# A change to a kernel

A Trainium2 kernel in Tile. Each change is traced through the code before it is run; then its result is given, and at the end why.

## The inputs

From the reference program:

~~~python
D_MODEL = 1024
BATCH = 1
SEQ = 512
DEPTH = 2
GLA_HEADS = 4
GLA_DK = 64
GLA_DV = 128
GLA_RANK = 16
GLA_TAU = 16.0
GLA_CHUNK = 64
DIFF_HEADS = 4
DIFF_DH = 64
DIFF_DV = 2 * DIFF_DH
Q_BLOCK = 128
A_QK = GLA_HEADS * GLA_DK
A_V = GLA_HEADS * GLA_DV
B_QK = DIFF_HEADS * 2 * DIFF_DH
B_V = DIFF_HEADS * DIFF_DV
EVEN_IN = 2 * A_QK + 2 * A_V + GLA_RANK + 2 * B_QK + B_V
EVEN_MIX = A_V + B_V
DIL_PATTERNS = ((128, 1), (512, 4), (2048, 16))
DIL_GROUPS = 3
DIL_HEADS = 4
DIL_DH = 128
ODD_IN = DIL_GROUPS * 3 * DIL_HEADS * DIL_DH
ODD_MIX = DIL_HEADS * DIL_DH
D_FF = 2816
CONV_W = 3
EPS = 1e-6
N_EVEN = (DEPTH + 1) // 2
N_ODD = DEPTH // 2
kernel_name = "hybrid_gla_diffattn_dilated_convffn"
_drawn_inputs = setup_inputs
def setup_inputs(seed: int = 0) -> dict:
    key = jax.random.key(seed)
    ks = iter(jax.random.split(key, 32))
    nrm = lambda shape, scale: jax.random.normal(next(ks), shape, jnp.float32) * scale
    gain = lambda shape: 1.0 + nrm(shape, 0.02)
    return {
        "x": nrm((BATCH, SEQ, D_MODEL), 1.0),
        "norm_mix": gain((DEPTH, D_MODEL)),
        "norm_ffn": gain((DEPTH, D_MODEL)),
        "ev_w_in": nrm((N_EVEN, D_MODEL, EVEN_IN), D_MODEL ** -0.5),
        "ev_w_a2": nrm((N_EVEN, GLA_RANK, A_QK), GLA_RANK ** -0.5),
        "ev_b_a": nrm((N_EVEN, A_QK), 0.1),
        "ev_gla_gain": gain((N_EVEN, GLA_DV)),
        "ev_dq_gain": gain((N_EVEN, DIFF_DH)),
        "ev_dk_gain": gain((N_EVEN, DIFF_DH)),
        "ev_lq1": nrm((N_EVEN, DIFF_DH), 0.1),
        "ev_lk1": nrm((N_EVEN, DIFF_DH), 0.1),
        "ev_lq2": nrm((N_EVEN, DIFF_DH), 0.1),
        "ev_lk2": nrm((N_EVEN, DIFF_DH), 0.1),
        "ev_diff_gain": gain((N_EVEN, DIFF_DV)),
        "ev_w_out": nrm((N_EVEN, EVEN_MIX, D_MODEL), EVEN_MIX ** -0.5),
        "od_w_in": nrm((N_ODD, D_MODEL, ODD_IN), D_MODEL ** -0.5),
        "od_q_gain": gain((N_ODD, DIL_DH)),
        "od_k_gain": gain((N_ODD, DIL_DH)),
        "od_w_out": nrm((N_ODD, ODD_MIX, D_MODEL), ODD_MIX ** -0.5),
        "ffn_w_up": nrm((DEPTH, D_MODEL, 2 * D_FF), D_MODEL ** -0.5),
        "ffn_conv_w": nrm((DEPTH, CONV_W, 1, 2 * D_FF), CONV_W ** -0.5),
        "ffn_conv_b": nrm((DEPTH, 2 * D_FF), 0.01),
        "ffn_w_down": nrm((DEPTH, D_FF, D_MODEL), D_FF ** -0.5),
    }
def setup_inputs(seed=0):
    import zlib
    import numpy as np
    out = dict(_drawn_inputs(seed))
    spreads = {}
    factors = {'norm_ffn': 3.058,
     'ev_b_a': 3.018,
     'ev_gla_gain': 6.433,
     'ev_dq_gain': 4.656,
     'ev_dk_gain': 5.064,
     'ev_lq1': 6.298,
     'ev_lk1': 8.0,
     'ev_diff_gain': 4.884,
     'od_q_gain': 8.0,
     'od_k_gain': 8.0,
     'ffn_conv_b': 6.316,
     'ev_lq2': 8.0,
     'ev_lk2': 8.0}
    for name, (base, spread) in spreads.items():
        noise = np.random.default_rng([zlib.crc32(name.encode()), seed]).standard_normal(out[name].shape)
        drawn = base * np.exp(spread * noise) if base else spread * noise
        out[name] = __import__('jax').numpy.asarray(drawn.astype(out[name].dtype))
    for name, factor in factors.items():
        out[name] = (out[name] * factor).astype(out[name].dtype)
    return out
~~~

## The kernel

This version passes the check below. Parts that the changes do not touch are left out, as marked.

~~~python
import heapq
from contextlib import ExitStack
import numpy as np
import concourse.bass as bass
import concourse.tile as tile
from concourse import mybir
from concourse._compat import with_exitstack
F32 = mybir.dt.float32
F32R = mybir.dt.float32r
BF16 = mybir.dt.bfloat16
I32 = mybir.dt.int32
AF = mybir.ActivationFunctionType
ALU = mybir.AluOpType
AX = mybir.AxisListType
PSUM = bass.MemoryType.PSUM
P = 128
S = 512
D = 1024
DC = D // P
NT = S // P
DFF = 2816
NF = DFF // P
EPS = 1e-6
NEG = -1e30
C_ID, C_E0, C_E1, C_B, C_SU, C_LT, C_SM = (i * P for i in range(7))
C_MC = C_SM + 8
C_MB = C_MC + P
C_MD = C_MB + P
C_N = C_MD + P
def constants():
    i = np.arange(P)
    col, row = i[None, :], i[:, None]
    same = (row // 64) == (col // 64)
    c = np.zeros((P, C_N), np.float32)
    c[:, C_ID:C_ID + P] = np.eye(P)
    c[:, C_E0:C_E0 + P] = np.where((col < 64) & (row <= col), -1 / 16, 0)
    c[:, C_E1:C_E1 + P] = np.where(col < 64, np.where((row > col) & (row < 64), 1 / 16, 0),
                                   np.where((row >= 64) & (row <= col), -1 / 16, 0))
    c[:, C_B:C_B + P] = np.where(same & (row <= col), 1 / 16, 0)
    c[:, C_SU:C_SU + P] = np.where(row > col, 1 / 16, 0)
    c[:, C_MC:C_MC + P] = np.where(col > row, NEG, 0)
    c[:, C_MB:C_MB + P] = np.where(col < row, NEG, 0)
    c[:, C_MD:C_MD + P] = np.where((row % 4 == col % 4) & (col <= row), 0, NEG)
    c[:, C_LT:C_LT + P] = np.where(row <= col, 1, 0)
    c[:, C_SM + 0] = 1 / 16
    c[:, C_SM + 1] = np.where(i < 64, 1 / 16, 0)
    c[:, C_SM + 2] = np.where(i < 64, 1, 0)
    c[:, C_SM + 3] = np.where(i < 64, 0.125, 0)
    c[:, C_SM + 4] = np.where(i < 64, 0, 0.125)
    c[:, C_SM + 5] = 1.0
    c[:, C_SM + 6] = EPS
    return c
@with_exitstack
def trunk_kernel(ctx: ExitStack, tc: tile.TileContext, x, norm_mix, norm_ffn, ev_w_in, ev_w_a2, ev_b_a,
                 ev_gla_gain, ev_dq_gain, ev_dk_gain, ev_lq1, ev_lk1, ev_lq2, ev_lk2, ev_diff_gain, ev_w_out,
                 od_w_in, od_q_gain, od_k_gain, od_w_out, ffn_w_up, ffn_conv_w, ffn_conv_b, ffn_w_down,
                 consts, out):
    nc = tc.nc
    V, A, G, T = nc.vector, nc.scalar, nc.gpsimd, nc.tensor
    per = ctx.enter_context(tc.tile_pool(name="per", bufs=1))
    wp = ctx.enter_context(tc.tile_pool(name="wp", bufs=2))
    sm = ctx.enter_context(tc.tile_pool(name="sm", bufs=4))
    tmp = ctx.enter_context(tc.tile_pool(name="tmp", bufs=2))
    ps = ctx.enter_context(tc.tile_pool(name="ps", bufs=8, space=PSUM))
    dr = ctx.enter_context(tc.tile_pool(name="dr", bufs=1, space=bass.MemoryType.DRAM))
    ctx.enter_context(tc.manual_schedule(engines={T.engine}))
    def bank():
        return ps.tile([P, 512], F32, name="bank")
    LN_EXP = "natural_log_exp_and_others"
    A.preload_act_table_set(LN_EXP)
    cst = per.tile([P, C_MC], F32, name="cst")
    A.dma_start(cst[:, C_ID:C_ID + P], consts[:, C_ID:C_ID + P])
    ident = cst[:, C_ID:C_ID + P]
    ones = cst[:, C_SM + 5:C_SM + 6]
    def con(c0, n=P):
        return cst[:, c0:c0 + n]
    SLAB = 1088
    slabs = []
    def add(src, a, b):
        slabs.append((src, a, b))
    def rows(w, r0, nk, c0, n):
        return w[r0:r0 + nk * P, c0:c0 + n].rearrange("(k p) n -> p k n", p=P)
    loaded = []
    def load_next():
        src, a, b = slabs[len(loaded)]
        n = a * b
        raw = wp.tile([P, SLAB], F32, name="raw", bufs=3)
        hi = wp.tile([P, SLAB], F32R, name="hi", bufs=3)
        lo = wp.tile([P, SLAB], F32R, name="lo", bufs=3)
        nc.sync.dma_start(raw[:, :n].rearrange("p (a b) -> p a b", a=a), src)
        for c0 in range(0, n, SLAB):
            c1 = min(n, c0 + SLAB)
            A.activation(hi[:, c0:c1], raw[:, c0:c1], AF.Copy)
            V.tensor_tensor(out=lo[:, c0:c1], in0=raw[:, c0:c1], in1=hi.bitcast(F32)[:, c0:c1], op=ALU.subtract)
        v = [t[:, :n].rearrange("p (a b) -> p a b", a=a) for t in (hi, lo)]
        loaded.append(v)
    used = [0]
    def slab():
        i = used[0]
        used[0] += 1
        while len(loaded) < min(i + 3, len(slabs)):
            load_next()
        return loaded[i]
    w0, w1 = ev_w_in[0], od_w_in[0]
    def add_tok(w, c0, n):
        for k0 in range(0, DC, 2):
            add(rows(w, k0 * P, 2, c0, n), 2, n) if n == 512 else None
        if n != 512:
            for k0 in (0, 4):
                add(rows(w, k0 * P, 4, c0, n), 4, n)
    for c0, n in ((2576, 512), (1552, 512), (2064, 512), (0, 512), (1280, 272), (512, 512), (1024, 256)):
        add_tok(w0, c0, n)
    for r0 in (512, 0):
        for c0 in range(0, D, 256):
            add(rows(ev_w_out[0], r0, 4, c0, 256), 4, 256)
    LEAD = 2
    GROUPS = ((0, 8), (8, 8), (16, 6))
    def add_ffn(i):
        for gi, (f0, n) in enumerate(GROUPS):
            for j in range(f0 + (gi > 0), f0 + n + (gi < 2)):
                for half in (0, DFF):
                    add(rows(ffn_w_up[i], 0, 8, half + j * P, P), 8, P)
            for c in range(DC):
                add(rows(ffn_w_down[i], f0 * P, n, c * P, P), n, P)
# ... lines 125 to 130 left out
    xT = per.tile([P, DC, S], F32, name="xT")
    hhi = per.tile([P, DC, S], F32R, name="hhi")
    hlo = per.tile([P, DC, S], F32R, name="hlo")
    def split(hi, lo, src, gain):
        if gain is None:
            A.activation(hi, src, AF.Copy)
            V.tensor_tensor(out=lo, in0=src, in1=hi.bitcast(F32), op=ALU.subtract)
        else:
            A.activation(hi, src, AF.Copy, scale=gain)
            V.scalar_tensor_tensor(out=lo, in0=src, scalar=gain, in1=hi.bitcast(F32), op0=ALU.mult, op1=ALU.subtract)
    def rsqrt(dst, ss, scale):
        shape = list(dst.shape)
        a = sm.tile(shape, F32, name=f"rs_a{shape[1]}")
        y = sm.tile(shape, F32, name=f"rs_y{shape[1]}")
        u = sm.tile(shape, F32, name=f"rs_u{shape[1]}")
        V.tensor_scalar(a, ss, scale, EPS, ALU.mult, ALU.add)
        A.activation(y, a, AF.Ln)
        A.activation(y, y, AF.Exp, scale=-0.5)
        V.tensor_tensor(out=u, in0=y, in1=y, op=ALU.mult)
        V.scalar_tensor_tensor(out=u, in0=u, scalar=-0.5, in1=a, op0=ALU.mult, op1=ALU.mult)
        V.scalar_tensor_tensor(out=dst, in0=u, scalar=1.5, in1=y, op0=ALU.add, op1=ALU.mult)
    def to_h(c, gain):
        split(hhi[:, c], hlo[:, c], xT[:, c], gain[:, c:c + 1])
    sqacc = [None]
    def sumsq(c, first):
        if first:
            sqacc[0] = per.tile([P, S], F32, name="sqacc", tag="row", bufs=1)
            A.activation(sqacc[0], xT[:, c], AF.Square)
        else:
            sq = tmp.tile([P, S], F32, name="sq")
            A.activation(sq, xT[:, c], AF.Square)
            V.tensor_tensor(out=sqacc[0], in0=sqacc[0], in1=sq, op=ALU.add)
    def rstd_of(cols):
        n = len(cols)
        pb = bank()
        for i, v in enumerate(cols):
            T.matmul(pb[:, i:i + 1], v, ones, start=(i == 0), stop=(i == n - 1))
        r = per.tile([P, n], F32, name=f"rstd{n}", bufs=2)
        rsqrt(r, pb[:, :n], 1.0 / D)
        return r
    def rstd_rows(r):
        pb = bank()
        for t in range(NT):
            T.matmul(pb[:, t * P:(t + 1) * P], r[:, t:t + 1].to_broadcast([P, P]), ident, start=(t == 0), stop=(t == NT - 1))
        bc = per.tile([P, S], F32, name="rstd_bc", tag="row", bufs=1)
        A.activation(bc, pb, AF.Copy)
        return bc
    prm = per.tile([P, 40], F32, name="prm")
# ... lines 179 to 184 left out
    conv = [per.tile([P, 4, 2 * NF], F32, name=f"conv{i}") for i in range(2)]
    lam = per.tile([P, 1], F32, name="lam")
    maskb = per.tile([P, 4, P], BF16, name="maskb")
    bident, b_mc, b_mb, b_md = (maskb[:, i] for i in range(4))
    rstd = per.tile([P, NT], F32, name="rstd4", bufs=2)
    now = [0.0]
    events = []
    count = [0]
    def at(delay, fn, tag):
        count[0] += 1
        heapq.heappush(events, (now[0] + delay, count[0], tag, fn))
    def fire():
        while events and events[0][0] <= now[0]:
            heapq.heappop(events)[3]()
    def pe(us):
        now[0] += us
    def run(steps):
        for us in steps:
            pe(us)
            fire()
    def drain(tag):
        while any(e[2] == tag for e in events):
            e = heapq.heappop(events)
            now[0] = max(now[0], e[0])
            e[3]()
    PASS = 0.216 / 512
    def tok_gemm(n, lhs, evict, before=None):
        ps = [bank() for _ in range(NT)]
        nsl = 4 if n == 512 else 2
        kper = DC // nsl
        for s in range(nsl):
            whi, wlo = slab()
            if before is not None:
                before(s)
            for t in range(NT):
                for k in range(kper):
                    kc = s * kper + k
                    for j, (a, b) in enumerate(((hhi, whi), (hhi, wlo), (hlo, whi))):
                        T.matmul(ps[t][:, :n], lhs(a[:, kc], t), b[:, k, :n],
                                 start=(kc == 0 and j == 0), stop=(kc == DC - 1 and j == 2))
                if s == nsl - 1:
                    evict(t, ps[t])
                yield 3 * kper * n * PASS
    def nat(v, t):
        return v[:, t * P:(t + 1) * P]
    def feat_gemm(nk, ncol, rhi, rlo, evict):
        whi, wlo = slab()
        for d in range(ncol // P):
            ps = bank()
            for k in range(nk):
                for j, (w, r) in enumerate(((whi, rhi), (wlo, rhi), (whi, rlo))):
                    T.matmul(ps, w[:, k, d * P:(d + 1) * P], r(k), start=(k == 0 and j == 0),
                             stop=(k == nk - 1 and j == 2))
            evict(d, ps)
            yield 3 * nk * 512 * PASS
    def add_x(d, ps):
        V.tensor_tensor(out=xT[:, d], in0=xT[:, d], in1=ps, op=ALU.add)
    def heads(v, n=4):
        return v.rearrange("p (h d) -> p h d", h=n)
    def norm_scale(src, nh, r=None):
        sq = tmp.tile([P, S], F32, name="sq")
# ... lines 246 to 249 left out
        ss = sm.tile([P, nh], F32, name=f"ss{nh}")
        V.tensor_reduce(out=ss, in_=heads(sq, nh), axis=AX.X, op=ALU.add)
        rr = sm.tile([P, nh], F32, name=f"rr{nh}")
# ... lines 253 to 256 left out
    def transposes(src):
        pt = bank()
        for h in range(4):
            T.transpose(pt[:, h * P:(h + 1) * P], src[:, h * P:(h + 1) * P], ident)
        pe(0.43)
        return heads(pt)
    def qk_evict(dst, gain, nh, r, tag, then=None):
        def f(t, ps):
            rr = norm_scale(ps, nh, r(t))
            qn = tmp.tile([P, S], F32, name="qn", bufs=3)
            V.tensor_tensor(out=heads(qn, nh), in0=heads(ps, nh),
                            in1=rr.unsqueeze(2).to_broadcast([P, nh, 512 // nh]), op=ALU.mult)
            def tr():
                pt = transposes(qn)
                if gain is None:
                    A.activation(dst[:, :, t * P:(t + 1) * P], pt, AF.Copy)
                else:
                    A.activation(dst[:, :, t * P:(t + 1) * P], pt, AF.Copy, scale=gain)
                if then is not None:
                    then(t)
            at(6.5 + t, tr, tag)
        return f
    def scaled(dst, r, c0=0, n=512, then=None):
        def f(t, ps):
            A.activation(dst[:, t, c0:c0 + n], ps[:, :n], AF.Copy, scale=r(t))
            if then is not None:
                then(t)
        return f
    def r0(t):
        return rstd[:, t:t + 1]
    with tc.tile_pool(name="m0", bufs=1) as m0, tc.tile_pool(name="t0", bufs=2) as t0:
        def t8(name, dt=F32):
            return m0.tile([P, 4, 512], dt, name=name, tag="t8", bufs=8)
        def t2(shape, name):
            return t0.tile(shape, F32, name=name, tag="t2", bufs=8)
        xh = [t8(f"xh{i}") for i in range(2)]
        xv = x[0].rearrange("(t p) d -> p t d", p=P)
        rowsa = t2([16, P], "rowsa")
        A.dma_start(rowsa, norm_mix.rearrange("l (c p) -> (l c) p", p=P))
        for i in range(4):
            nc.sync.dma_start(xh[i // 2][:, :, i % 2 * 256:i % 2 * 256 + 256], xv[:, :, i * 256:(i + 1) * 256])
            if i < 3:
                load_next()
        rb, mk, lqk = t2([P, P], "rb"), t2([P, 3, P], "mk"), t2([P, 4, 64], "lqk")
        ct = [t2([2 * NF, 4, P], f"ct{i}") for i in range(2)]
        V.memset(rb, 0.0)
        def load_params():
            L = nc.sync
            L.dma_start(cst[:, P:], consts[:, P:C_MC])
            L.dma_start(rb[0:16], norm_ffn.rearrange("l (c p) -> (l c) p", p=P))
            for i, a in enumerate((ev_gla_gain, ev_diff_gain, od_q_gain, od_k_gain)):
                L.dma_start(rb[16 + i:17 + i], a)
            for m in range(2):
                L.dma_start(rb[20:21, 64 * m:64 * m + 64], ev_dq_gain)
                L.dma_start(rb[21:22, 64 * m:64 * m + 64], ev_dk_gain)
            L.dma_start(mk, consts[:, C_MC:].rearrange("p (a b) -> p a b", a=3))
            for i, a in enumerate((ev_lq1, ev_lk1, ev_lq2, ev_lk2)):
                L.dma_start(lqk[:, i], a.to_broadcast([P, 64]))
            for i in range(2):
                L.dma_start(ct[i][:, 0:3], ffn_conv_w[i, :, 0].rearrange("q (c p) -> c q p", p=P))
                L.dma_start(ct[i][:, 3], ffn_conv_b[i].rearrange("(c p) -> c p", p=P))
        def prepare_params():
            pp = bank()
            T.transpose(pp[:, :P], rb, ident)
            pe(0.1)
            V.tensor_copy(prm[:, 16:38], pp[:, :22])
            V.tensor_scalar(prm[:, 34:35], prm[:, 34:35], prm[:, 35:36], float(P) ** -0.5, ALU.mult, ALU.mult)
            V.tensor_scalar(prm[:, 36:37], prm[:, 36:37], prm[:, 37:38], 0.125, ALU.mult, ALU.mult)
            V.tensor_scalar(prm[:, 33:34], prm[:, 33:34], 1.0 - (0.8 - 0.6), None, ALU.mult)
            V.tensor_copy(bident, ident)
            V.tensor_copy(maskb[:, 1:4], mk)
            lp = t2([P, 2, 64], "lp")
            le = t2([P, 2], "le")
            lv = lqk.rearrange("p (m q) d -> p m q d", q=2)
            V.tensor_tensor(out=lp, in0=lv[:, :, 0], in1=lv[:, :, 1], op=ALU.mult)
            V.tensor_reduce(out=le, in_=lp, axis=AX.X, op=ALU.add)
            A.activation(le, le, AF.Exp)
            V.tensor_scalar(lam, le[:, 0:1], le[:, 1:2], 0.8 - 0.6, ALU.subtract, ALU.add)
            for i in range(2):
                pc = bank()
                for q in range(4):
                    T.transpose(pc[:, q * 2 * NF:(q + 1) * 2 * NF], ct[i][:, q], ident[:2 * NF, :2 * NF])
                pe(0.3)
                V.tensor_copy(conv[i].rearrange("p q c -> p (q c)"), pc[:, :8 * NF])
        def first_rstd():
            ss = t2([P, NT, 2], "ss")
            for i in range(2):
                for t in range(NT):
                    junk = tmp.tile([P, S], F32, name="sq")
                    A.activation(junk, xh[i][:, t], AF.Square, accum_out=ss[:, t, i:i + 1])
            sst = t2([P, NT], "sst")
            V.tensor_reduce(out=sst, in_=ss, axis=AX.X, op=ALU.add)
            rsqrt(rstd, sst, 1.0 / D)
        def x_chunks(pair):
            for c in (2 * pair, 2 * pair + 1):
                px = bank()
                for t in range(NT):
                    T.transpose(px[:, t * P:(t + 1) * P], xh[c // 4][:, t, c % 4 * P:c % 4 * P + P], ident)
                pe(0.43)
                split(hhi[:, c], hlo[:, c], px, gmix[0][:, c:c + 1])
                if c % 2:
                    A.activation(xT[:, c], px, AF.Copy)
                else:
                    V.tensor_copy(xT[:, c], px)
# ... lines 361 to 364 left out
        def before(s):
            if s < 3:
                x_chunks(s + 1)
            if s == 2:
                first_rstd()
                load_params()
                at(12.0, prepare_params, "params")
        bv, qT, kT, aqk, ag, ohi, olo, av = (t8("bv"), t8("qT"), t8("kT"), t8("aqk"), t8("ag"), t8("ohi", F32R),
                                             t8("olo", F32R), t8("av"))
        wa2 = m0.tile([32, 256], F32, name="wa2")
        V.memset(wa2, 0.0)
        G.dma_start(wa2[0:16], ev_w_a2[0])
        G.dma_start(wa2[16:17], ev_b_a)
        ar = m0.tile([P, NT, 32], F32, name="ar")
        V.memset(ar, 0.0)
        V.memset(ar[:, :, 16:17], 1.0)
        def head_norm(src, n, dst_hi, dst_lo, gain, gate, tag):
            rr = norm_scale(src, 4)
            if gate is not None:
                V.tensor_tensor(out=src, in0=src, in1=gate, op=ALU.mult)
            on = tmp.tile([P, S], F32, name="qn", bufs=3)
            V.tensor_tensor(out=heads(on), in0=heads(src), in1=rr.unsqueeze(2).to_broadcast([P, 4, P]), op=ALU.mult)
            def tr():
                split(dst_hi[:, :, n * P:(n + 1) * P], dst_lo[:, :, n * P:(n + 1) * P], transposes(on), gain)
            at(7.5, tr, tag)
        FILL = 2.3
        def diff_scores(i):
            n, h = divmod(i, 4)
            nk = (n + 1) * P
            pr, zs = [], []
            for m in range(2):
                sc = bank()
                rs = slice(64 * m, 64 * m + 64)
                T.matmul(sc[:, :nk], qT[rs, h, n * P:(n + 1) * P], kT[rs, h, :nk], start=True, stop=False)
                T.matmul(sc[:, n * P:nk], bident, b_mc, start=False, stop=True)
                pe(0.05 + 4 * nk * PASS)
                nm = sm.tile([P, 1], F32, name="nm")
                V.reduce_max(out=nm, in_=sc[:, :nk], axis=AX.X, negate=True)
                p = t2([P, 512], f"p{m}")
                z = sm.tile([P, 1], F32, name=f"z{m}")
                A.activation(p[:, :nk], sc[:, :nk], AF.Exp, bias=nm, accum_out=z)
                V.reciprocal(z, z)
                pr.append(p)
                zs.append(z)
            V.tensor_scalar(zs[1], zs[1], lam, None, ALU.mult)
            V.tensor_scalar(pr[1][:, :nk], pr[1][:, :nk], zs[1], None, ALU.mult)
            V.scalar_tensor_tensor(out=pr[0][:, :nk], in0=pr[0][:, :nk], scalar=zs[0], in1=pr[1][:, :nk],
                                   op0=ALU.mult, op1=ALU.subtract)
            at(5.5, lambda: diff_tr(n, h, pr[0]), "diff")
            if i < 15:
                at(FILL + 0.55 * (n + 1), lambda: diff_scores(i + 1), "diff")
        def diff_tr(n, h, w):
            nk = (n + 1) * P
            pt = bank()
            for j in range(n + 1):
                T.transpose(pt[:, j * P:(j + 1) * P], w[:, j * P:(j + 1) * P], ident)
            pe(0.107 * (n + 1))
            wT = t2([P, 512], "wT")
            A.activation(wT[:, :nk], pt[:, :nk], AF.Copy)
            at(2.5, lambda: diff_pv(n, h, wT), "diff")
        po = {}
        def diff_pv(n, h, wT):
            if h == 0:
                po[n] = bank()
            for j in range(n + 1):
                T.matmul(po[n][:, h * P:(h + 1) * P], wT[:, j * P:(j + 1) * P], bv[:, j, h * P:(h + 1) * P],
                         start=(h == 0 and j == 0), stop=(h == 3 and j == n))
            pe(0.218 * (n + 1))
            if h == 3:
                o = t0.tile([P, 512], F32, name="o")
                A.activation(o, po[n], AF.Copy)
                head_norm(o, n, ohi, olo, g_diff, None, "diff")
                if n == NT - 1:
                    at(0.5, lambda: gla_sums(0), "gla")
        def after_k(t):
            if t == NT - 1:
                at(1.0, lambda: diff_scores(0), "diff")
        la = m0.tile([P, NT, 4, 64], F32, name="la")
        St = m0.tile([P, 4, P], F32, name="St")
        Ss = m0.tile([P, 4, P], F32, name="Ss")
        scl = m0.tile([P, 4], F32, name="scl")
        V.memset(scl, 1.0)
        atts = [m0.tile([P, 4, P], F32, name=f"att{i}") for i in range(2)]
        for a in atts:
            V.memset(a, 0.0)
        ltm = con(C_LT).bitcast(I32)[:, None, :].to_broadcast([P, 4, P])
        def gate_fix(t, c0, n):
            g = ag[:, t, c0:c0 + n]
            e = t0.tile([P, 256], F32, name="e", bufs=1)
            A.activation(e, g, AF.Exp, scale=-1.0)
            V.tensor_scalar(e, e, 1.0, None, ALU.add)
            V.reciprocal(e, e)
            V.tensor_tensor(out=g, in0=g, in1=e, op=ALU.mult)
        def agr_evict(t, ps):
            A.activation(ar[:, t, 0:16], ps[:, 256:272], AF.Copy, scale=r0(t))
            scaled(ag, r0, 256, 256)(t, ps)
            at(14.0 + 4 * t, lambda: gate_fix(t, 256, 256), "gla")
            at(1.0, lambda: decay1(t), "gla")
        def decay1(t):
            pt = bank()
            T.transpose(pt[:32, :P], ar[:, t], ident)
            pe(0.1)
            arT = t0.tile([32, P], F32, name="arT")
            V.tensor_copy(arT, pt[:32, :P])
            at(2.0, lambda: decay2(t, arT), "gla")
        def decay2(t, arT):
            py = bank()
            T.matmul(py[:, :256], arT, wa2, start=True, stop=True)
            pe(0.43)
            y = t0.tile([P, 256], F32, name="y", bufs=1)
            e = t0.tile([P, 256], F32, name="ey", bufs=1)
            A.activation(y, py[:, :256], AF.Copy)
            V.scalar_tensor_tensor(out=e, in0=y, scalar=-1.0, in1=y, op0=ALU.mult, op1=ALU.min)
            A.activation(e, e, AF.Exp)
            A.activation(e, e, AF.Ln, bias=1.0)
            V.scalar_tensor_tensor(out=la[:, t].rearrange("p h d -> p (h d)"), in0=y, scalar=0.0, in1=e, op0=ALU.min,
                                   op1=ALU.subtract)
        GTICK = 8.5
        def gla_sums(n):
            lt = la[:, n]
            pe_, pb = bank(), bank()
            for u, c in enumerate((C_E0, C_E1)):
                T.matmul(pe_[:, u * 256:u * 256 + 256], con(c), lt, start=(u == 0), stop=(u == 1))
            for u, c in enumerate((C_B, C_SU)):
                T.matmul(pb[:, u * 256:u * 256 + 256], con(c), lt, start=(u == 0), stop=(u == 1))
            pe(1.75)
            ee = t2([P, 2, 4, 64], "ee")
            eb = t2([P, 2, 4, 64], "eb")
            A.activation(ee.rearrange("p a h d -> p (a h d)"), pe_, AF.Exp)
            A.activation(eb.rearrange("p a h d -> p (a h d)"), pb, AF.Exp)
            q = heads(aqk[:, n, 0:256])
            k = heads(aqk[:, n, 256:512])
            ks = t2([P, 4, 2, 64], "ks")
            qs = t2([P, 4, 2, 64], "qs")
            V.scalar_tensor_tensor(out=ks[:, :, 0], in0=ee[:, 0], scalar=con(C_SM + 2, 1), in1=k, op0=ALU.mult,
                                   op1=ALU.mult)
            V.tensor_tensor(out=ks[:, :, 1], in0=ee[:, 1], in1=k, op=ALU.mult)
            for u in range(2):
                V.scalar_tensor_tensor(out=qs[:, :, u], in0=eb[:, 0], scalar=con(C_SM + 3 + u, 1), in1=q,
                                       op0=ALU.mult, op1=ALU.mult)
            kd = None
            if n < NT - 1:
                kd = t2([P, 4, 2, 64], "kd")
                for u in range(2):
                    V.tensor_tensor(out=kd[:, :, u], in0=eb[:, 1], in1=k, op=ALU.mult)
            at(5.0, lambda: gla_tr(n, ks, qs, kd), "gla")
            if n < NT - 1:
                at(GTICK, lambda: gla_sums(n + 1), "gla")
        def gla_tr(n, ks, qs, kd):
            ksT = t2([P, 4, P], "ksT")
            qsT = t2([P, 4, P], "qsT")
            A.activation(ksT, transposes(ks.rearrange("p h a d -> p (h a d)")), AF.Copy)
            V.tensor_copy(qsT, transposes(qs.rearrange("p h a d -> p (h a d)")))
            at(3.0, lambda: gla_att(n, ksT, qsT, kd), "gla")
        def gla_att(n, ksT, qsT, kd):
            pa = bank()
            for h in range(4):
                T.matmul(pa[:, h * P:(h + 1) * P], ksT[:, h], qsT[:, h], start=(h == 0), stop=(h == 3))
            pe(0.87)
            V.copy_predicated(out=atts[n % 2], mask=ltm, data=heads(pa))
            when_av(lambda: gla_out(n, qsT, kd))
        av_done = []
        waiting = []
        def when_av(fn):
            if av_done:
                at(1.2, fn, "gla")
            else:
                waiting.append(fn)
        def after_av(t):
            if t == NT - 1:
                av_done.append(1)
                for i, fn in enumerate(waiting):
                    at(1.0 + 3 * i, fn, "gla")
        def gla_out(n, qsT, kd):
            lt = la[:, n]
            po = bank()
            for h in range(4):
                hs = slice(h * P, (h + 1) * P)
                T.matmul(po[:, hs], atts[n % 2][:, h], av[:, n, hs], start=(h == 0), stop=(h == 3 and n == 0))
                if n > 0:
                    T.matmul(po[:, hs], qsT[:, h], Ss[:, h], start=False, stop=(h == 3))
            pe(0.87 if n == 0 else 1.75)
            o = t0.tile([P, 512], F32, name="o")
            A.activation(o, po, AF.Copy)
            if n < NT - 1:
                pd = bank()
                for r in (0, 64):
                    for h in range(4):
                        T.matmul(pd[r:r + 64, 2 * h:2 * h + 2], lt[:, h], con(C_SM, 2), start=(h == 0), stop=False)
                        T.matmul(pd[r:r + 64, 8 + 2 * h:10 + 2 * h], la[:, n + 1, h], con(C_SM, 2), start=False,
                                 stop=(h == 3))
                dd = t0.tile([P, 16], F32, name="dd")
                A.activation(dd, pd[:, :16], AF.Exp)
                V.tensor_copy(scl[64:128, :], dd[64:128, 8:16].rearrange("p (h u) -> p h u", u=2)[:, :, 1])
                pv = bank()
                for h in range(4):
                    hs = slice(h * P, (h + 1) * P)
                    T.matmul(pv[:, hs], kd[:, h], av[:, n, hs], start=(h == 0), stop=(h == 3))
                pe(1.6)
                pvv = heads(pv)
                if n == 0:
                    V.tensor_copy(St, pvv)
                else:
                    for h in range(4):
                        V.scalar_tensor_tensor(out=St[:, h], in0=St[:, h], scalar=dd[:, 2 * h:2 * h + 1],
                                               in1=pvv[:, h], op0=ALU.mult, op1=ALU.add)
                for h in range(4):
                    V.tensor_scalar(Ss[:, h], St[:, h], scl[:, h:h + 1], None, ALU.mult)
            if n == 0:
                drain("gate")
            head_norm(o, n, oahi, oalo, g_gla, ag[:, n], "gla")
        def agr1_evict(t, ps):
            scaled(ag, r0, 0, 256)(t, ps)
            at(4.0 * t, lambda: gate_fix(t, 0, 256), "gate")
        run(tok_gemm(512, nat, scaled(bv, r0), before))
        run(tok_gemm(512, nat, qk_evict(qT, g_dqk, 8, r0, "diff")))
        run(tok_gemm(512, nat, qk_evict(kT, None, 8, r0, "diff", after_k)))
        run(tok_gemm(512, nat, scaled(aqk, r0)))
        run(tok_gemm(272, nat, agr_evict))
        oahi, oalo = t8("oahi", F32R), t8("oalo", F32R)
        run(tok_gemm(512, nat, scaled(av, r0, then=after_av)))
        run(tok_gemm(256, nat, agr1_evict))
        for half, (hi, lo) in enumerate(((ohi, olo), (oahi, oalo))):
            drain(("diff", "gla")[half])
            for c0 in range(0, DC, 2):
                def ev(d, ps, c0=c0, half=half):
                    add_x(c0 + d, ps)
                    if half == 1:
                        to_h(c0 + d, gffn[0])
                        sumsq(c0 + d, c0 + d == 0)
                run(feat_gemm(4, 256, lambda k: hi[:, k], lambda k: lo[:, k], ev))
    def ffn(i, done):
        with tc.tile_pool(name=f"f{i}", bufs=2) as fp:
            def up(j):
                whi, wlo = slab()
                ps = bank()
                for kc in range(DC):
                    for m, (w, r) in enumerate(((whi, hhi), (wlo, hhi), (whi, hlo))):
                        T.matmul(ps, w[:, kc], r[:, kc], start=(kc == 0 and m == 0),
                                 stop=(kc == DC - 1 and m == 2))
                pe(3 * DC * 512 * PASS)
                return ps
            def conv3(ps, j, name):
                u = fp.tile([P, S], F32, name="u" + name)
                c = fp.tile([P, S], F32, name="c" + name)
                V.tensor_tensor(out=u, in0=ps, in1=bc, op=ALU.mult)
                cw = [conv[i][:, q, j:j + 1] for q in range(4)]
                A.activation(c, u, AF.Identity, bias=cw[3], scale=cw[2])
                V.scalar_tensor_tensor(out=c[:, 1:], in0=u[:, :S - 1], scalar=cw[1], in1=c[:, 1:], op0=ALU.mult,
                                       op1=ALU.add)
                V.scalar_tensor_tensor(out=c[:, 2:], in0=u[:, :S - 2], scalar=cw[0], in1=c[:, 2:], op0=ALU.mult,
                                       op1=ALU.add)
                return c
            ghi, glo = {}, {}
            def gate(j, pg, pv):
                cg = conv3(pg, j, "g")
                cv = conv3(pv, NF + j, "v")
                silu = A.activation(cg, cg, AF.Silu)
                if j == NF - 1:
                    tc.keep_in_program_order(A.preload_act_table_set(LN_EXP))
                V.tensor_tensor(out=cv, in0=cg, in1=cv, op=ALU.mult)
                ghi[j] = fp.tile([P, S], F32R, name="ghi", bufs=10)
                glo[j] = fp.tile([P, S], F32R, name="glo", bufs=10)
                split(ghi[j], glo[j], cv, None)
            def chunk(j):
                pg = up(j)
                gate(j, pg, up(NF + j))
                fire()
            def down(gi):
                f0, n = GROUPS[gi]
                last = gi == len(GROUPS) - 1
                def part(c, w, ps, ks):
                    for k in ks:
                        for m, (a, b) in enumerate(((w[0], ghi), (w[1], ghi), (w[0], glo))):
                            T.matmul(ps, a[:, k], b[f0 + k], start=(k == 0 and m == 0), stop=(k == n - 1 and m == 2))
                    pe(3 * len(ks) * 512 * PASS)
                def end(c, ps):
                    add_x(c, ps)
                    if last:
                        done(c)
                first = min(LEAD, DC) if last else 0
                pend = []
                for c in range(first):
                    w, ps = slab(), bank()
                    part(c, w, ps, range(n - 1))
                    pend.append((c, w, ps))
                for c, w, ps in pend:
                    part(c, w, ps, (n - 1,))
                    end(c, ps)
                for c in range(first, DC):
                    w, ps = slab(), bank()
                    part(c, w, ps, range(n))
                    fire()
                    end(c, ps)
            pg, pv = up(0), up(NF)
            bc = rstd_rows(rstd_of([nat(sqacc[0], t) for t in range(NT)]))
            gate(0, pg, pv)
            for gi, (f0, n) in enumerate(GROUPS):
                for j in range(f0 + 1, f0 + n + (gi < 2)):
                    chunk(j)
                down(gi)
            drain("out")
    def done0(c):
        to_h(c, gmix[1])
        sumsq(c, c == 0)
    ffn(0, done0)
    def v1(v, t):
        return v.rearrange("p (l r) -> p r l", r=4)[:, t]
    views = (nat, v1, v1)
    rs8 = [None]
    def make_rs8(s):
        if s == 2:
            rs8[0] = rstd_of([views[g](sqacc[0], t) for g in range(2) for t in range(NT)])
    def rs1(g, t):
        i = min(g, 1) * NT + t
        return rs8[0][:, i:i + 1]
    with tc.tile_pool(name="m1", bufs=1) as m1:
        def t8(name, dt=F32):
            return m1.tile([P, 4, 512], dt, name=name, tag="t8", bufs=4)
        st0 = m1.tile([P, NT, 2, 4], F32, name="st0")
        st12 = m1.tile([P, NT, 2, 2, 4], F32, name="st12")
        st = [st0, st12[:, :, 0], st12[:, :, 1]]
        PR = [m1.tile([P, 4, 7, P], F32, name="PR0")] + [m1.tile([P, 4, NT, P], F32, name=f"PR{g}") for g in (1, 2)]
        vts = [m1.tile([P, NT, 512], F32, name=f"vt{g}") for g in range(3)]
        fac = []
        weighed = set()
        def probs(dst, sc, g, t, h):
            nm = sm.tile([P, 1], F32, name="nm")
            V.reduce_max(out=nm, in_=sc, axis=AX.X, negate=True)
            V.tensor_scalar(st[g][:, t, 0, h:h + 1], nm, -1.0, None, ALU.mult)
            A.activation(dst, sc, AF.Exp, bias=nm, accum_out=st[g][:, t, 1, h:h + 1])
# ... lines 696 to 726 left out
        def factors():
            by_tok = "(t p) c -> p t c"
            by_res = "(l r) c -> l r c"
            d12 = dr.tile([S, 16], F32, name="d12")
            s12 = m1.tile([P, NT, 2, 2, 4], F32, name="s12")
# ... lines 732 to 734 left out
            mx = m1.tile([P, NT, 4], F32, name="mx")
            V.tensor_tensor(out=mx, in0=sn[0][:, :, 0], in1=sn[1][:, :, 0], op=ALU.max)
            V.tensor_tensor(out=mx, in0=mx, in1=sn[2][:, :, 0], op=ALU.max)
            eg = m1.tile([P, 3, NT, 4], F32, name="eg")
            ef = m1.tile([P, NT, 2, 4], F32, name="ef")
            for g in range(3):
                V.tensor_tensor(out=eg[:, g], in0=sn[g][:, :, 0], in1=mx, op=ALU.subtract)
            A.activation(eg.rearrange("p g t h -> p (g t h)"), eg.rearrange("p g t h -> p (g t h)"), AF.Exp)
            den = m1.tile([P, NT, 4], F32, name="den")
            dt = m1.tile([P, NT, 4], F32, name="dt")
# ... lines 745 to 752 left out
            e12 = dr.tile([S, 8], F32, name="e12")
            f12 = m1.tile([P, NT, 2, 4], F32, name="f12")
            G.dma_start(e12.rearrange(by_tok, p=P), ef.rearrange("p t g h -> p t (g h)"))
            G.dma_start(f12.rearrange("p t g h -> p t (g h)"), e12.rearrange(by_res, r=4))
            fac.extend((eg[:, 0], f12[:, :, 0], f12[:, :, 1]))
            for i in range(12):
                at(14.0 + 3.0 * i, lambda i=i: weigh((1, 2, 0)[i // 4], i % 4), "weigh")
        def weigh(g, h):
            nb = 7 if g == 0 else 4
            for b in range(nb):
                t = (b + 1) // 2 if g == 0 else b
                V.tensor_scalar(PR[g][:, h, b], PR[g][:, h, b], fac[g][:, t, h:h + 1], None, ALU.mult)
            def tr():
                for b0 in range(0, nb, 4):
                    n = min(4, nb - b0)
                    pt = bank()
                    for b in range(n):
                        T.transpose(pt[:, b * P:(b + 1) * P], PR[g][:, h, b0 + b], ident)
                    pe(0.107 * n)
                    A.activation(PR[g][:, h, b0:b0 + n].rearrange("p b k -> p (b k)"), pt[:, :n * P], AF.Copy)
                weighed.add((g, h))
            at(1.5, tr, "weigh")
        def pv(groups, h):
            po = bank()
            blocks = [(g, b) for g in groups for b in range(7 if g == 0 else 4)]
            for i, (g, b) in enumerate(blocks):
                t, kb = ((b + 1) // 2, b // 2) if g == 0 else (b, b)
                T.matmul(po[:, t * P:(t + 1) * P], vts[g][:, kb, h * P:(h + 1) * P], PR[g][:, h, b], start=(i == 0),
                         stop=(i == len(blocks) - 1))
            pe(0.218 * len(blocks))
            return po
        def pv12(h):
            if not {(1, h), (2, h)} <= weighed:
                at(2.0, lambda: pv12(h), "pv")
                return
            po = pv((1, 2), h)
            A.activation(oacc[:, h].rearrange("p (l r) -> p r l", r=4), po.rearrange("p (r l) -> p r l", r=4), AF.Copy)
        def after_k(g, q, k):
            def f(t):
                if t == NT - 1:
                    at(1.0, lambda: scores(g, 0, q, k), "scores")
            return f
        for g in range(3):
            q, k = t8("q"), t8("k")
            def r1(t, g=g):
                return rs1(g, t)
            run(tok_gemm(512, views[g], qk_evict(q, g_odd, 4, r1, "scores"), make_rs8 if g == 0 else None))
            run(tok_gemm(512, views[g], qk_evict(k, None, 4, r1, "scores", after_k(g, q, k))))
        oacc = m1.tile([P, 4, S], F32, name="oacc")
# ... lines 802 to 815 left out
            def ev1(d, ps, c0=c0):
                add_x(c0 + d, ps)
                to_h(c0 + d, gffn[1])
                sumsq(c0 + d, c0 + d == 0)
            run(feat_gemm(4, 256, lambda k: o1hi[:, k], lambda k: o1lo[:, k], ev1))
    ov = out[0].rearrange("(t p) d -> p t d", p=P)
    def done1(c):
        def tr():
            pt = bank()
            for t in range(NT):
                T.transpose(pt[:, t * P:(t + 1) * P], xT[:, c, t * P:(t + 1) * P], ident)
            pe(0.43)
            yo = tmp.tile([P, NT, P], F32, name="qn", bufs=3)
            A.activation(yo, pt.rearrange("p (t d) -> p t d", t=NT), AF.Copy)
            A.dma_start(ov[:, :, c * P:(c + 1) * P], yo)
        at(2.0, tr, "out")
    ffn(1, done1)
_INS = ['x', 'norm_mix', 'norm_ffn', 'ev_w_in', 'ev_w_a2', 'ev_b_a', 'ev_gla_gain', 'ev_dq_gain', 'ev_dk_gain',
        'ev_lq1', 'ev_lk1', 'ev_lq2', 'ev_lk2', 'ev_diff_gain', 'ev_w_out', 'od_w_in', 'od_q_gain', 'od_k_gain',
        'od_w_out', 'ffn_w_up', 'ffn_conv_w', 'ffn_conv_b', 'ffn_w_down']
_OUTS = [((1, 512, 1024), 'float32')]
def kernel(**inputs):
# ... lines 838 to 844 left out
    for name in _INS + ['consts']:
        a = constants() if name == 'consts' else _np.ascontiguousarray(inputs[name])
        arrays[f"in_{name}_dram"] = a
        args.append(nc.dram_tensor(f"in_{name}_dram", a.shape, _mybir.dt.from_np(a.dtype), kind="ExternalInput").ap())
    for i, (shape, dtype) in enumerate(_OUTS):
        dt = _mybir.dt.from_np(_np.dtype(dtype))
        args.append(nc.dram_tensor(f"out_{i}_dram", shape, dt, kind="ExternalOutput").ap())
# ... lines 852 to 857 left out
~~~

## The check

Each version is built for the chip and then run in the instruction-level simulator with its race detector on. The run must end, and the outputs must be finite and agree with the reference within bounds. A version can fail by a data race, a semaphore race, a deadlock, NaN or inf, wrong values, a read of memory that it has not written, or a refusal by the build. The simulator fills memory that was never written with NaN and refuses most reads of bytes that still belong to an earlier tile. Tile gives a tile its slot at its first write; tiles of one tag take their slots in the order in which the code first writes them, while other ready work may be reordered; a deadlock over slots is found when the kernel is built. The race detector takes semaphore waits and drains, with what follows from them, as order. Queue order serves between TensorE's matmuls and transposes, except in the row-tile case below; on another engine it does not order a compute instruction's write after an earlier compute instruction's read, whatever the distance. It also counts as data races, when nothing orders them, two engines on one PSUM bank and 32-partition quadrant, reads included; two matmuls from different row tiles of one tiling mode into one bank and quadrant; and two Pool instructions in which different Q7 cores both read or both write the same 16 partitions, the cores being counted from each operand's start partition. A wait on an engine's compute instruction covers its earlier compute instructions. Most reads of SBUF or PSUM bytes last written under another tensor's name are refused, padding included.

## Change 1, to the kernel above

~~~diff
--- before.py
+++ after.py
@@ -22,10 +22,9 @@
 NF = DFF // P
 EPS = 1e-6
 NEG = -1e30
-C_ID, C_E0, C_E1, C_B, C_SU, C_LT, C_SM = (i * P for i in range(7))
-C_MC = C_SM + 8
-C_MB = C_MC + P
-C_MD = C_MB + P
+C_ID, C_LT, C_SM = 0, P, 2 * P
+C_KEEP = C_SM + 8
+C_E0, C_E1, C_B, C_SU, C_MC, C_MB, C_MD = (C_KEEP + i * P for i in range(7))
 C_N = C_MD + P
 def constants():
     i = np.arange(P)
@@ -68,7 +67,7 @@
         return ps.tile([P, 512], F32, name="bank")
     LN_EXP = "natural_log_exp_and_others"
     A.preload_act_table_set(LN_EXP)
-    cst = per.tile([P, C_MC], F32, name="cst")
+    cst = per.tile([P, C_KEEP], F32, name="cst")
     A.dma_start(cst[:, C_ID:C_ID + P], consts[:, C_ID:C_ID + P])
     ident = cst[:, C_ID:C_ID + P]
     ones = cst[:, C_SM + 5:C_SM + 6]
@@ -297,12 +296,14 @@
             nc.sync.dma_start(xh[i // 2][:, :, i % 2 * 256:i % 2 * 256 + 256], xv[:, :, i * 256:(i + 1) * 256])
             if i < 3:
                 load_next()
-        rb, mk, lqk = t2([P, P], "rb"), t2([P, 3, P], "mk"), t2([P, 4, 64], "lqk")
+        rb, mk, lqk, tr4 = t2([P, P], "rb"), t2([P, 3, P], "mk"), t2([P, 4, 64], "lqk"), t2([P, 4, P], "tr4")
+        tri = m0.tile([P, 4, P], F32R, name="tri")
         ct = [t2([2 * NF, 4, P], f"ct{i}") for i in range(2)]
         V.memset(rb, 0.0)
         def load_params():
             L = nc.sync
-            L.dma_start(cst[:, P:], consts[:, P:C_MC])
+            L.dma_start(cst[:, P:], consts[:, P:C_KEEP])
+            L.dma_start(tr4, consts[:, C_E0:C_MC].rearrange("p (a b) -> p a b", a=4))
             L.dma_start(rb[0:16], norm_ffn.rearrange("l (c p) -> (l c) p", p=P))
             for i, a in enumerate((ev_gla_gain, ev_diff_gain, od_q_gain, od_k_gain)):
                 L.dma_start(rb[16 + i:17 + i], a)
@@ -325,6 +326,7 @@
             V.tensor_scalar(prm[:, 33:34], prm[:, 33:34], 1.0 - (0.8 - 0.6), None, ALU.mult)
             V.tensor_copy(bident, ident)
             V.tensor_copy(maskb[:, 1:4], mk)
+            V.tensor_copy(tri, tr4)
             lp = t2([P, 2, 64], "lp")
             le = t2([P, 2], "le")
             lv = lqk.rearrange("p (m q) d -> p m q d", q=2)
@@ -387,7 +389,7 @@
             def tr():
                 split(dst_hi[:, :, n * P:(n + 1) * P], dst_lo[:, :, n * P:(n + 1) * P], transposes(on), gain)
             at(7.5, tr, tag)
-        FILL = 2.3
+        FILL = 2.4
         def diff_scores(i):
             n, h = divmod(i, 4)
             nk = (n + 1) * P
@@ -439,14 +441,13 @@
         def after_k(t):
             if t == NT - 1:
                 at(1.0, lambda: diff_scores(0), "diff")
-        la = m0.tile([P, NT, 4, 64], F32, name="la")
+        la = m0.tile([P, NT, 2, 256], F32R, name="la")
         St = m0.tile([P, 4, P], F32, name="St")
         Ss = m0.tile([P, 4, P], F32, name="Ss")
         scl = m0.tile([P, 4], F32, name="scl")
         V.memset(scl, 1.0)
-        atts = [m0.tile([P, 4, P], F32, name=f"att{i}") for i in range(2)]
-        for a in atts:
-            V.memset(a, 0.0)
+        att = m0.tile([P, 4, P], F32, name="att")
+        V.memset(att, 0.0)
         ltm = con(C_LT).bitcast(I32)[:, None, :].to_broadcast([P, 4, P])
         def gate_fix(t, c0, n):
             g = ag[:, t, c0:c0 + n]
@@ -464,7 +465,7 @@
             pt = bank()
             T.transpose(pt[:32, :P], ar[:, t], ident)
             pe(0.1)
-            arT = t0.tile([32, P], F32, name="arT")
+            arT = t0.tile([32, P], F32, name="arT", bufs=1)
             V.tensor_copy(arT, pt[:32, :P])
             at(2.0, lambda: decay2(t, arT), "gla")
         def decay2(t, arT):
@@ -472,22 +473,22 @@
             T.matmul(py[:, :256], arT, wa2, start=True, stop=True)
             pe(0.43)
             y = t0.tile([P, 256], F32, name="y", bufs=1)
-            e = t0.tile([P, 256], F32, name="ey", bufs=1)
+            e = t0.tile([P, 256], F32, name="e", bufs=1)
             A.activation(y, py[:, :256], AF.Copy)
             V.scalar_tensor_tensor(out=e, in0=y, scalar=-1.0, in1=y, op0=ALU.mult, op1=ALU.min)
             A.activation(e, e, AF.Exp)
             A.activation(e, e, AF.Ln, bias=1.0)
-            V.scalar_tensor_tensor(out=la[:, t].rearrange("p h d -> p (h d)"), in0=y, scalar=0.0, in1=e, op0=ALU.min,
-                                   op1=ALU.subtract)
-        GTICK = 8.5
+            V.scalar_tensor_tensor(out=y, in0=y, scalar=0.0, in1=e, op0=ALU.min, op1=ALU.subtract)
+            split(la[:, t, 0], la[:, t, 1], y, None)
+        GTICK = 7.0
         def gla_sums(n):
-            lt = la[:, n]
             pe_, pb = bank(), bank()
-            for u, c in enumerate((C_E0, C_E1)):
-                T.matmul(pe_[:, u * 256:u * 256 + 256], con(c), lt, start=(u == 0), stop=(u == 1))
-            for u, c in enumerate((C_B, C_SU)):
-                T.matmul(pb[:, u * 256:u * 256 + 256], con(c), lt, start=(u == 0), stop=(u == 1))
-            pe(1.75)
+            for b, q0 in ((pe_, 0), (pb, 2)):
+                for u in range(2):
+                    for m in range(2):
+                        T.matmul(b[:, u * 256:u * 256 + 256], tri[:, q0 + u], la[:, n, m], start=(u == 0 and m == 0),
+                                 stop=(u == 1 and m == 1))
+            pe(0.87)
             ee = t2([P, 2, 4, 64], "ee")
             eb = t2([P, 2, 4, 64], "eb")
             A.activation(ee.rearrange("p a h d -> p (a h d)"), pe_, AF.Exp)
@@ -521,7 +522,7 @@
             for h in range(4):
                 T.matmul(pa[:, h * P:(h + 1) * P], ksT[:, h], qsT[:, h], start=(h == 0), stop=(h == 3))
             pe(0.87)
-            V.copy_predicated(out=atts[n % 2], mask=ltm, data=heads(pa))
+            V.copy_predicated(out=att, mask=ltm, data=heads(pa))
             when_av(lambda: gla_out(n, qsT, kd))
         av_done = []
         waiting = []
@@ -536,11 +537,10 @@
                 for i, fn in enumerate(waiting):
                     at(1.0 + 3 * i, fn, "gla")
         def gla_out(n, qsT, kd):
-            lt = la[:, n]
             po = bank()
             for h in range(4):
                 hs = slice(h * P, (h + 1) * P)
-                T.matmul(po[:, hs], atts[n % 2][:, h], av[:, n, hs], start=(h == 0), stop=(h == 3 and n == 0))
+                T.matmul(po[:, hs], att[:, h], av[:, n, hs], start=(h == 0), stop=(h == 3 and n == 0))
                 if n > 0:
                     T.matmul(po[:, hs], qsT[:, h], Ss[:, h], start=False, stop=(h == 3))
             pe(0.87 if n == 0 else 1.75)
@@ -549,10 +549,11 @@
             if n < NT - 1:
                 pd = bank()
                 for r in (0, 64):
-                    for h in range(4):
-                        T.matmul(pd[r:r + 64, 2 * h:2 * h + 2], lt[:, h], con(C_SM, 2), start=(h == 0), stop=False)
-                        T.matmul(pd[r:r + 64, 8 + 2 * h:10 + 2 * h], la[:, n + 1, h], con(C_SM, 2), start=False,
-                                 stop=(h == 3))
+                    for j in range(16):
+                        i, h, m = j // 8, j // 2 % 4, j % 2
+                        T.matmul(pd[r:r + 64, 8 * i + 2 * h:8 * i + 2 * h + 2],
+                                 la.bitcast(F32)[:, n + i, m, 64 * h:64 * h + 64], con(C_SM, 2), start=(j == 0),
+                                 stop=(j == 15))
                 dd = t0.tile([P, 16], F32, name="dd")
                 A.activation(dd, pd[:, :16], AF.Exp)
                 V.tensor_copy(scl[64:128, :], dd[64:128, 8:16].rearrange("p (h u) -> p h u", u=2)[:, :, 1])
@@ -583,6 +584,7 @@
         run(tok_gemm(272, nat, agr_evict))
         oahi, oalo = t8("oahi", F32R), t8("oalo", F32R)
         run(tok_gemm(512, nat, scaled(av, r0, then=after_av)))
+        drain("diff")
         run(tok_gemm(256, nat, agr1_evict))
         for half, (hi, lo) in enumerate(((ohi, olo), (oahi, oalo))):
             drain(("diff", "gla")[half])
@@ -656,11 +658,14 @@
                     part(c, w, ps, range(n))
                     fire()
                     end(c, ps)
-            pg, pv = up(0), up(NF)
-            bc = rstd_rows(rstd_of([nat(sqacc[0], t) for t in range(NT)]))
-            gate(0, pg, pv)
+            p0 = up(0), up(NF)
+            r = rstd_of([nat(sqacc[0], t) for t in range(NT)])
+            p1 = up(1), up(NF + 1)
+            bc = rstd_rows(r)
+            gate(0, *p0)
+            gate(1, *p1)
             for gi, (f0, n) in enumerate(GROUPS):
-                for j in range(f0 + 1, f0 + n + (gi < 2)):
+                for j in range(f0 + (1 if gi else 2), f0 + n + (gi < 2)):
                     chunk(j)
                 down(gi)
             drain("out")
@@ -756,7 +761,7 @@
             G.dma_start(f12.rearrange("p t g h -> p t (g h)"), e12.rearrange(by_res, r=4))
             fac.extend((eg[:, 0], f12[:, :, 0], f12[:, :, 1]))
             for i in range(12):
-                at(14.0 + 3.0 * i, lambda i=i: weigh((1, 2, 0)[i // 4], i % 4), "weigh")
+                at(19.0 + 3.0 * i, lambda i=i: weigh((1, 2, 0)[i // 4], i % 4), "weigh")
         def weigh(g, h):
             nb = 7 if g == 0 else 4
             for b in range(nb):
~~~

### Trace

1. The diff, hunk by hunk.
- Constants: column layout becomes ID, LT, SM, then `C_KEEP` = 264, then E0, E1, B, SU, MC, MB, MD.
- `cst` shrinks from 776 to 264 columns.
- `tr4` is a ninth early tile of tag `t2` (8 slots); `tri` is new in `m0`, F32R; `load_params` and `prepare_params` fill them.
- `FILL` goes from 2.3 to 2.4.
- `la` becomes F32R [P,4,2,256] (hi/lo); one `att` replaces two.
- `arT` has one slot; decay2's `e` joins tag `e`, one slot.
- `GTICK` goes from 8.5 to 7.0; `gla_sums` runs 8 F32R matmuls over two banks.
- `gla_att` and `gla_out` use `att`; the `pd` loop is rewritten.
- `drain("diff")` goes in between the `av` GEMM and `run(tok_gemm(256, nat, agr1_evict))`.
- `ffn` does the first two chunks before `bc` is used.
- `weigh` starts at 19.0 instead of 14.0.

2. Constants. `consts[:, C_E0:C_MC]` is 4·128 = 512 columns, E0, E1, B, SU in that order, so `tri[:, q0 + u]` with q0 = 0 and 2 matches the old pairs. `consts[:, C_MC:]` is 384 columns, as `mk` wants. `cst[:, P:]` and `consts[:, P:C_KEEP]` are both 136 wide. LT, SM and the ones column stay inside `cst`. These indices agree.

3. Can the ninth `t2` tile lock the slots? First writes run `rowsa`, `rb`, `ss`, `sst`, `tr4`, `mk`, `lqk`, `ct0`, `ct1`, `lp`, `le`. `ct1` needs a slot from `rowsa`, `ss` or `sst`. `ss` ends at the reduce into `sst`, and `sst` ends at the first operation of `rsqrt`; neither depends on `ct1`. By the time `lp` is written, another of those slots is free. No cycle.

4. `arT` with one slot. The 272-wide GEMM steps 3·4·272·PASS = 1.38 us. `decay1(1)` is emitted before `decay2(0)`, since `decay2` comes 2.0 later. The copy into the second `arT` therefore waits for the matmul of `decay2(0)`, later in TensorE's fixed order. Does that matmul need the second copy? It reads `arT` 0 and `wa2` and writes a bank; only the extra `pt` bank stays held meanwhile. VectorE work that is ready may pass the blocked copy. No cycle. Tag `e`: each user finishes with its tile in the code that allocates it, so one slot delays but does not lock.

5. `la` and `tri` operands. `V.scalar_tensor_tensor(out=y, ...)` finishes `y`, then `split(la[:, t, 0], la[:, t, 1], y, None)` writes hi and lo. `gla_sums` uses F32R against F32R. Start flags: in each bank only u=0,m=0 starts; u=1,m=0 meets clear bits and overwrites its own 256 columns, and m=1 adds. The Trainium skill's PSUM page states this rule for a start that clears the whole bank. In `pd`, j=0 starts per quadrant pair r; column pair 8i+2h receives m=0 then m=1, with slice 64h:64h+64 of token block n+i. Same sums as before.

6. One `att`. The danger is `gla_att(n+1)` emitted before `gla_out(n)`. `gla_out` follows by 1.2 once `av_done` is set. Is it set by then? After the `k` GEMM, aqk, 272 and av take 20.7+11.0+20.7 = 52.5 us of steps. Event time before the end adds at most about 38. The diff chain starts 10.5 in and takes 4·Σ(2.5+0.98(n+1)) ≈ 79, then 8 more: at least 97, before the step granularity. So diff ends after `av_done`, and `gla_out(n)` precedes `gla_att(n+1)`, which is about 7 later. This suspicion closes.

7. The added drain moves the GLA chain relative to the last GEMM. Who writes `ag[:, 0, 0:256]` before `head_norm(o, n, oahi, oalo, g_gla, ag[:, n], "gla")`? Only `agr1_evict`, through `scaled(ag, r0, 0, 256)`, in the 256 GEMM. The guard in `gla_out` is `if n == 0: drain("gate")`, which only runs gate events already queued. So the schedule must be run by hand.
- Let p be `now` after the last `diff_pv`. It queues `tr` at p+7.5 ("diff") and `gla_sums(0)` at p+0.5 ("gla").
- The drain pops every event in time order while a "diff" one remains. `gla_sums(0)` runs at p+0.5, `pe(0.87)` gives p+1.37; `gla_tr(0)` is at p+6.37 and `gla_sums(1)` at p+8.37.
- `gla_tr(0)` runs before `tr`; two `transposes` of 0.43 give p+7.23; `gla_att(0)` is at p+10.23.
- `tr` at p+7.5 ends at p+7.93. No "diff" event is left, so the drain ends.

8. The 256 GEMM starts at p+7.93 with nsl = 2, kper = 4, a step of 3·4·256·PASS = 1.296. Evictions occur only for s = 1, so the first comes after the fire that ends step 4.
- Step 1 ends at 9.23: `gla_sums(1)` fires, giving 10.10.
- Step 2 ends at 11.39: `gla_att(0)` (10.23) fires, giving 12.26; `gla_out(0)` is queued for 13.46 as `av_done` holds.
- Step 3 ends at 13.56: `gla_out(0)` fires. Even a slip of one step puts it at step 4's end, 14.85, still before any eviction.

No gate event exists yet, so `drain("gate")` returns at once. `V.tensor_tensor(out=src, in0=src, in1=gate, op=ALU.mult)` then reads `ag[:, 0]`, 512 columns, of which only 256:512 have been written by `agr_evict`. The eviction's write comes later in program order, so dependency tracking makes it follow the read. No wait can repair this.

9. What do those bytes hold? `ag` is a `t8` tile. Its slot is either fresh (NaN) or a former `xh` slot, whose bytes belong to another tile and are refused. Both are reads of bytes nobody wrote under `ag`. Before the change diff had no drain here, so the agr1 GEMM ran while diff was still going and its evictions came before `gla_out(0)`.

10. Remaining places. `ffn`: slab order 0, NF, 1, NF+1 matches `add_ffn`; banks 2+1+2+1 = 6 of 8; the loop starts at 2 for the first group. `weigh` is only later. Space: +2 KiB `tri`, +4 `la`, −2 `cst`, −2 `att`, −0.5 `arT`, −1 `ey`: about +0.5 KiB; the total cannot be formed. `factors`, `norm_scale`, `scores` and `kernel` are partly left out and are not relied on.

11. Forecast. The layout, slot and PSUM suspicions close. The early `gla_out(0)` does not: its gate operand is read in half before its writer is emitted, on every schedule. A read of unwritten or foreign bytes should come first.

Verdict before the run: it reads memory that it has not written, or goes out of bounds (chance of passing: 6 in 100).

### Result

The version read memory that it had not written, or went out of bounds.

~~~text
RuntimeError: Attempt to read data for sbuf tensor ag_149 (id: 39) accessed memory that's partially uninitialized
~~~

## Trying a fix

Steps 7 and 8 found it: `ag_149` is the gate tile, partially uninitialized because columns 0:256 of `ag[:, 0]` lack their write. The added `drain("diff")` is the fault; without it, `agr1_evict` is emitted before `gla_out(0)`, and the single `att` keeps its order.

~~~diff
--- before.py
+++ after.py
@@ -585,5 +585,4 @@
         oahi, oalo = t8("oahi", F32R), t8("oalo", F32R)
         run(tok_gemm(512, nat, scaled(av, r0, then=after_av)))
-        drain("diff")
         run(tok_gemm(256, nat, agr1_evict))
         for half, (hi, lo) in enumerate(((ohi, olo), (oahi, oalo))):
~~~

From the end of the `k` GEMM, the 256 GEMM ends by about 62.9 + 38 = 101 us, while the diff chain ends no earlier than 97 and `gla_out(0)` comes about 12 later, so all evictions and queued gates precede it. `gla_att(1)` still follows `gla_out(0)`. Bank use returns to the passing schedule. The remaining risk is a hidden fault in the new F32R sums or a tolerance; the tile space is unchanged. Chance of passing: 88 in 100.

The patched version passed the check.

The run confirms that without `drain("diff")` the read of `ag[:, 0]` finds its columns written; the patched version was not run on a chip. The patch cures the fault and adds no order, but gives up finishing the diff chain before the last GEMM. "no earlier than 97" is false: about 94, and the conclusion holds. "Bank use returns to the passing schedule" is false too: `FILL`, `GTICK`, `gla_sums` and the opening of `ffn` stay changed. Event times alone still protect the read; `when_av` could also wait for the last `agr1_evict`.

## Why change 1 failed

The rule comes from the code and the check: Tile tracks dependencies in the order in which the code writes accesses, so a read emitted before its writer gets no wait for it, and the simulator refuses the unwritten bytes.

In the kernel before the change no drain preceded the last GEMM, so its evictions came before `gla_out(0)`.

A chip would be harmed: the code multiplies by stale bytes (not run).

The trace in hindsight. Step 8 decided it, with the drain traced in step 7; its times (9.23, 11.39, 13.46, 13.56) recount correctly.

Step 6 is false in "at least 97": the `FILL` delay follows only 15 of the 16 `diff_scores`, so the lower bound is about 94 after the end of the `k` GEMM. That still exceeds 52.5 + 38 = 90.5, so the conclusion stands.

Step 7's "Only `agr1_evict`" omits `gate_fix(t, 0, 256)`, which also writes those columns, but only once `agr1_evict` has queued it.

The message says uninitialized, which fits step 9's fresh slot and not a former `xh` one. Step 3's list of first writes passes over the left-out lines 361 to 364. The patched version passed with the other hunks in place, so none of them failed the check there, though no run tested one alone.

To carry over. When a drain or a delay changes in an event-scheduled emission, replay the queue by hand and check that each consumer's gate covers every producer of its operand; draining a tag does nothing if the producer has not yet queued its events.
